# A change to a kernel

A Trainium2 kernel in Tile. Each change is traced through the code before it is run; then its result is given, and at the end why.

## The inputs

From the reference program:

~~~python
D_MODEL = 1024
BATCH = 1
SEQ = 1024
DEPTH = 1
PLE_DIM = 256
NSA_HEADS = 8
NSA_KV_GROUPS = 2
NSA_REP = NSA_HEADS // NSA_KV_GROUPS
NSA_HEAD_DIM = 64
NSA_WIDTH = NSA_HEADS * NSA_HEAD_DIM
CMP_BLOCK = 32
CMP_STRIDE = 16
SEL_BLOCK = 64
N_SEL = 16
WINDOW = 512
SEL_Q_CHUNK = 16
MLA_HEADS = 8
Q_LORA = 256
KV_LORA = 128
QK_NOPE = 64
QK_ROPE = 32
V_DIM = 64
MLA_WIDTH = MLA_HEADS * V_DIM
ROPE_THETA = 10000.0
MAX_POS_OFFSET = 4096
D_FF = 2816
CONV_WIDTH = 3
Q_BLOCK = 128
EPS = 1e-6
NEG = -1e30
BIG = 1e9
IN_SIZES = (NSA_WIDTH, 6 * NSA_KV_GROUPS * NSA_HEAD_DIM, 3 * NSA_HEADS, Q_LORA, KV_LORA, QK_ROPE, 2 * D_MODEL)
N_IN = NSA_WIDTH + 6 * NSA_KV_GROUPS * NSA_HEAD_DIM + 3 * NSA_HEADS + Q_LORA + KV_LORA + QK_ROPE + 2 * D_MODEL
kernel_name = 'hybrid_nsa_mla_gated_convffn_ple'
~~~

The reference program's inputs, by name, type and shape:

~~~text
x: float32 [1, 1024, 1024]
p: float32 [1, 1, 1024, 256]
positions: int32 [1, 1024]
g_pre_mix: float32 [1, 1024]
w_in: float32 [1, 1024, 3768]
nsa_pos_k: float32 [1, 32, 64]
nsa_pos_v: float32 [1, 32, 64]
nsa_ck_w1: float32 [1, 2048, 64]
nsa_ck_b1: float32 [1, 64]
nsa_ck_w2: float32 [1, 64, 64]
nsa_cv_w1: float32 [1, 2048, 64]
nsa_cv_b1: float32 [1, 64]
nsa_cv_w2: float32 [1, 64, 64]
mla_g_q: float32 [1, 256]
mla_w_uq: float32 [1, 256, 768]
mla_g_kv: float32 [1, 128]
mla_w_ukv: float32 [1, 128, 1024]
w_br_nsa: float32 [1, 512, 1024]
w_br_mla: float32 [1, 512, 1024]
w_o: float32 [1, 1024, 1024]
g_post_mix: float32 [1, 1024]
g_pre_ffn: float32 [1, 1024]
w_up: float32 [1, 1024, 5632]
w_conv: float32 [1, 3, 5632]
b_conv: float32 [1, 5632]
w_down: float32 [1, 2816, 1024]
g_post_ffn: float32 [1, 1024]
w_ple: float32 [1, 256, 1024]
w_ple_gate: float32 [1, 1024, 1024]
g_ple: float32 [1, 1024]
~~~

## The kernel

This version passes the check below. Parts that the changes do not touch are left out, as marked.

~~~python
import math
from contextlib import ExitStack
import concourse.bass as bass
import concourse.tile as tile
from concourse import mybir
from concourse._compat import with_exitstack
F32 = mybir.dt.float32
F32R = mybir.dt.float32r
BF = mybir.dt.bfloat16
AF = mybir.ActivationFunctionType
OP = mybir.AluOpType
AX = mybir.AxisListType
PSUM = bass.MemoryType.PSUM
DRAM = bass.MemoryType.DRAM
T = 1024
D = 1024
NT = T // 128
NK = D // 128
EPS = 1e-6
NEG = -1e30
FF = 2816
NF = FF // 128
N_IN = 3768
INV_FREQ = [1.0, 0.5623413324356079, 0.3162277638912201, 0.17782793939113617,
            0.10000000149011612, 0.05623413249850273, 0.03162277489900589,
            0.017782794311642647, 0.009999999776482582, 0.005623413249850273,
            0.003162277629598975, 0.0017782794311642647, 0.0010000000474974513,
            0.000562341301701963, 0.0003162277571391314, 0.00017782794020604342]
def dap(t, off, dims):
    return bass.AP(tensor=t.tensor, offset=t.offset + off, ap=[list(d) for d in dims])
def f32(a):
    return a.bitcast(F32)
class Item:
# ... lines 34 to 40 stand in the diff
        self.items, self.n_load, self.n_split, self.pos = [], 0, 0, 0
        self.parts = None
        self.part_bufs = 2
    def add(self, item):
        self.items.append(item)
        return item
    def _load(self):
# ... lines 48 to 54 stand in the diff
        shape = [int(n) for n in it.src.shape[1:]]
        if len(shape) == 2:
            dst = dst.rearrange("p (a b) -> p a b", b=shape[1])
        if len(shape) == 3:
            dst = dst.rearrange("p (a b c) -> p a b c", b=shape[1], c=shape[2])
            for j in range(shape[1]):
                self.nc.sync.dma_start(dst[:, :, j], it.src[:, :, j])
# ... lines 62 to 68 stand in the diff
        it = self.items[self.n_split]
        raw = it.raw[:it.parts, :it.cols]
        if it.custom:
            if it.alloc is None:
                return False
            it.alloc(raw)
        elif it.alloc is None and self.parts is None:
            return False
        else:
            if it.alloc is not None:
                hi, lo = it.alloc()
            else:
                hi = self.parts([128, 1024], F32R, "whi", bufs=self.part_bufs)
                lo = self.parts([128, 1024], F32R, "wlo", bufs=self.part_bufs)
                hi, lo = hi[:it.parts, :it.cols], lo[:it.parts, :it.cols]
            nc.scalar.activation(hi, raw, AF.Copy)
            nc.vector.tensor_sub(lo, raw, f32(hi))
            it.hl = (hi, lo)
        self.n_split += 1
        return True
    def splits(self, upto):
        while self.n_split < min(upto, len(self.items)):
            self.loads()
# ... lines 92 to 99 stand in the diff
        self.loads()
    def get(self, ahead=1):
        i = self.pos
        self.splits(i + 1)
        self.pos += 1
        self.splits(i + 1 + ahead)
        return self.items[i].hl
def attend(units, fills):
    t, start = 0.0, []
    for u in units:
        start.append(t)
        t += len(u.T)
    start.append(t)
    ev, last = [], -20.0
    for k, u in enumerate(units):
        lo = start[k - u.back + 1] if k >= u.back else -20.0
        lo = max(lo, last, start[k] - 24.0)
        if u.after is not None:
            lo = max(lo, start[k - 1] + u.after)
        last = max(start[k] - 8.0, lo + 1.0)
        if u.hook is not None:
            ev.append((start[k] + u.at, -1, u.hook))
        for j, f in enumerate(u.S):
            ev.append((lo + (last - lo) * (j + 0.5) / len(u.S), 0, f))
        for j, fs in enumerate(u.T):
            for d, f in enumerate(fs):
                ev.append((start[k] + j + d * 1.0, 1 + len(fs) - d, f))
    for a, da, b, db, fs in fills:
        t0, t1 = start[a] + da, start[b] + db
        for j, f in enumerate(fs):
            ev.append((t0 + (t1 - t0) * (j + 0.5) / len(fs), 9, f))
    for _, _, f in sorted(ev, key=lambda e: e[:2]):
        f()
@with_exitstack
def tile_hybrid_layer(ctx: ExitStack, tc: tile.TileContext, x, p, positions, g_pre_mix, w_in,
                      nsa_pos_k, nsa_pos_v, nsa_ck_w1, nsa_ck_b1, nsa_ck_w2, nsa_cv_w1, nsa_cv_b1,
                      nsa_cv_w2, mla_g_q, mla_w_uq, mla_g_kv, mla_w_ukv, w_br_nsa, w_br_mla, w_o,
                      g_post_mix, g_pre_ffn, w_up, w_conv, b_conv, w_down, g_post_ffn, w_ple,
                      w_ple_gate, g_ple, out):
    nc = tc.nc
    class Pool:
        def __init__(self, name, **kw):
            self.es = ExitStack()
            if kw.get("space") is not DRAM:
                kw.setdefault("reuse_waits", "tile")
            self.pool = self.es.enter_context(tc.tile_pool(name=name, bufs=1, **kw))
        def __call__(self, shape, dt, name, bufs=1):
# ... lines 147 to 152 left out
    W = Weights(nc, wpool, 3)
    def mm3(ps, lh, ll, rh, rl, start, stop, more=False):
        nc.tensor.matmul(ps, lh, rh, start=start, stop=False, skip_group_check=more)
        nc.tensor.matmul(ps, lh, rl, start=False, stop=False, skip_group_check=more)
        nc.tensor.matmul(ps, ll, rh, start=False, stop=stop, skip_group_check=more)
    def split_evac(hi, lo, ps):
        nc.scalar.activation(hi, ps, AF.Copy)
        nc.vector.tensor_sub(lo, ps, f32(hi))
    def split_pool(hi, lo, src, g=1):
        nc.scalar.activation(hi, src, AF.Copy)
        (nc.gpsimd if g else nc.vector).tensor_tensor(lo, src, f32(hi), op=OP.subtract)
    def bcast_row(t, n):
        return dap(t, 0, [[0, 128], [1, n]])
    ident = consts([128, 128], F32, "ident")
    nc.gpsimd.memset(ident, 1.0)
    nc.gpsimd.affine_select(ident, ident, pattern=[[1, 128]], compare_op=OP.is_equal, fill=0.0,
                            base=0, channel_multiplier=-1)
    identb = consts([128, 128], BF, "identb")
    nc.gpsimd.tensor_copy(identb, ident)
    mdiag = consts([128, 128], BF, "mdiag")
    nc.gpsimd.memset(mdiag, 0.0)
    nc.gpsimd.affine_select(mdiag, mdiag, pattern=[[-1, 128]], compare_op=OP.is_ge, fill=NEG,
                            base=0, channel_multiplier=1)
    mfar = consts([128, 128], BF, "mfar")
    nc.gpsimd.memset(mfar, 0.0)
    nc.gpsimd.affine_select(mfar, mfar, pattern=[[1, 128]], compare_op=OP.is_ge, fill=NEG,
                            base=-1, channel_multiplier=-1)
    mcmp = consts([128, NT, 64], BF, "mcmp")
    nc.gpsimd.memset(mcmp, 0.0)
    nc.gpsimd.affine_select(mcmp, mcmp, pattern=[[128, NT], [-16, 64]], compare_op=OP.is_ge,
                            fill=NEG, base=-31, channel_multiplier=1)
    stat = consts([128, 64], F32, "stat")
    gates = consts([128, NT, 24], F32, "gates")
    wcT = consts([128, 4, 2 * NF], F32, "wcT")
    mhalf = consts([128, 2], F32, "mhalf")
    nc.gpsimd.memset(mhalf, -0.5)
    def rsqrt(st):
        nc.gpsimd.tensor_scalar(st, st, EPS, None, op0=OP.add)
        nc.gpsimd.tensor_tensor(st, st, mhalf[:, :int(st.shape[1])], op=OP.pow)
    def in_cols(c0, n=128):
        return dap(w_in, c0, [[N_IN, 128], [128 * N_IN, NK], [1, n]])
    items1 = [W.add(Item(dap(w_in, 1280 + 2 * c * 128 * N_IN, [[N_IN, 128], [128 * N_IN, 2], [1, 440]]),
                         880, custom=True)) for c in range(4)]
    W.add(Item(in_cols(1720), 1024))
    uq_items = [W.add(Item(dap(mla_w_uq, k * 128 * 768, [[768, 128], [1, 768]]), 768, custom=True))
                for k in range(2)]
    ukv_item = W.add(Item(dap(mla_w_ukv, 0, [[1024, 128], [1, 1024]]), 1024, custom=True))
    NM = 3
    for c0 in [1720 + 128 * m for m in range(1, NM)] + [512, 640, 768, 1024]:
        W.add(Item(in_cols(c0), 1024))
    for c in range(2):
        W.add(Item(dap(w_in, 896 + 4 * c * 128 * N_IN,
                       [[N_IN, 128], [128 * N_IN, 4], [256, 2], [1, 128]]), 1024))
    for c0 in [0, 128, 256, 384] + [1720 + 128 * m for m in range(NM, 16)]:
        W.add(Item(in_cols(c0), 1024))
# ... lines 208 to 216 stand in the diff
        chunks.append(range(n, n + size))
        n += size
    assert n == NF
    down_items = [[[W.add(Item(dap(w_down, f * 128 * D, [[D, 128], [1, D]]), D, custom=True)),
                    W.add(Item(g_d[f][:, :], T, custom=True))] for f in fs] for fs in chunks]
    wpg_items = [W.add(Item(dap(w_ple_gate, k * 128 * D, [[D, 128], [1, D]]), D, custom=True)) for k in range(NK)]
    ple_items = [W.add(Item(dap(w_ple, k * 128 * D, [[D, 128], [1, D]]), D, custom=True)) for k in range(2)]
    def into(hi, lo):
        return lambda raw: split_evac(hi, lo, raw)
    def take(items):
        W.splits(W.pos + len(items))
        W.pos += len(items)
    gm_d = dram([16, 128, T], F32, "gm_d")
    x2_d = dram([NT, 128, D], F32, "x2_d")
    q_d = dram([8, 2, 96, T], F32, "q_d")
    k_d = dram([4, 2, 128, T], F32, "k_d")
    kr_d = dram([2, 32, T], F32, "kr_d")
    v_d = dram([8, NT, 128, 128], F32, "v_d")
    ps1 = Pool("ps1", space=PSUM)
    def bank():
        return ps1([128, 512], F32, "pT", bufs=3)
    def two_banks():
        return ps1([128, 2, 512], F32, "sc", bufs=2)
    hp = Pool("hp", side="right")
    hh, hl = [None, None], [None, None]
    for c in (1, 0):
        hh[c], hl[c] = hp([128, NK, 512], F32R, f"hh{c}"), hp([128, NK, 512], F32R, f"hl{c}")
    def tok(a, k, t):
        return a[t // 4][:, k, (t % 4) * 128:(t % 4 + 1) * 128]
    W.parts = Pool("wparts", side="right")
    gmp = Pool("gmp", side="right")
    a0 = Pool("a0", side="right")
    cth, ctl = a0([128, 3, T], F32R, "cth"), a0([128, 3, T], F32R, "ctl")
    a1 = Pool("a1", side="right")
    gpm = a1([128, D], F32, "gpm")
    w1h, w1l = a1([128, NK, 440], F32R, "w1h"), a1([128, NK, 440], F32R, "w1l")
    xts = {}
    def load_x(t):
        xts[t] = a1([128, D], F32, "xt", bufs=5)
        nc.sync.dma_start(xts[t], x[0, t * 128:(t + 1) * 128, :])
    posi = a1([8, 128], mybir.dt.int32, "posi")
    gqk = a1([128, 384], F32, "gqk")
    load_x(0)
    nc.sync.dma_start(posi, dap(positions, 0, [[128, 8], [1, 128]]))
    nc.sync.dma_start(gpm, bcast_row(g_pre_mix, D))
    W.loads()
    W.fetch(items1[3], a1, "xt", 5)
# ... lines 264 to 268 left out
    for c, it in enumerate(items1):
        it.alloc = (lambda c: lambda raw: split_evac(
            w1h[:, 2 * c:2 * c + 2], w1l[:, 2 * c:2 * c + 2],
            raw.rearrange("p (a b) -> p a b", b=440)))(c)
    def prep(t):
# ... lines 274 to 277 left out
        ps = two_banks().rearrange("p a (b m) -> p (a b) m", m=128)
        ts = slice((t % 4) * 128, (t % 4 + 1) * 128)
        n = NK if t else 4
        for b in range(0, NK, n):
            cs = slice(b * 128, (b + n) * 128)
# ... lines 283 to 286 left out
            split_evac(hh[t // 4][:, b:b + n, ts], hl[t // 4][:, b:b + n, ts], ps[:, b:b + n])
# ... lines 288 to 292 left out
        ps = bank()
# ... lines 294 to 305 left out
    for i, f in enumerate(INV_FREQ):
# ... lines 307 to 311 left out
    nc.vector.tensor_scalar(kk, ang, 1.0 / (2.0 * math.pi), 12582912.0, op0=OP.mult, op1=OP.add)
    nc.vector.tensor_scalar(kk, kk, 12582912.0, None, op0=OP.subtract)
# ... lines 314 to 316 left out
    for c in (c1, c2, c3):
        nc.vector.scalar_tensor_tensor(ang, kk, -c, ang, op0=OP.mult, op1=OP.add)
# ... lines 319 to 322 left out
    nc.vector.tensor_scalar(kk, kk, -1.0, 0.5 * math.pi, op0=OP.mult, op1=OP.add)
# ... lines 324 to 328 left out
    def tok1(t):
        ps = bank()
        for k in range(NK):
            mm3(ps[:, :440], tok(hh, k, t), tok(hl, k, t), w1h[:, k], w1l[:, k], k == 0, k == NK - 1)
# ... lines 333 to 352 left out
    def tok1_tr(t):
        ts = slice(t * 128, (t + 1) * 128)
        ps = bank().rearrange("p (a b) -> p a b", b=128)
# ... lines 356 to 362 left out
    def fproj2(evacs):
        wts = [[a.rearrange("p (k m) -> p k m", m=128) for a in W.get(ahead=int(j == 0))]
               for j in range(len(evacs))]
        for c in range(2):
            cs = slice(c * 512, (c + 1) * 512)
            for (wh, wl), evac in zip(wts, evacs):
                ps = bank()
                for k in range(NK):
                    mm3(ps, wh[:, k], wl[:, k], hh[c][:, k], hl[c][:, k], k == 0, k == NK - 1)
# ... lines 372 to 374 left out
    def merge_evac(m):
        hold = {}
        def run(c, cs, ps):
            if c == 0:
                hold["t"] = gmp([128, T], F32, "gms", bufs=2)
# ... lines 380 to 396 left out
    def ukv_split(raw):
        r = raw.rearrange("p (h s d) -> p s h d", s=2, d=64)
        split_evac(wkh, wkl, r[:, 0])
        split_evac(wvh, wvl, r[:, 1])
    for k, it in enumerate(uq_items):
        it.alloc = into(wuh[:, k], wul[:, k])
    ukv_item.alloc = ukv_split
    take(uq_items + [ukv_item])
    def mla_q(t):
        ts = slice(t * 128, (t + 1) * 128)
        qm = a2([128, 8, 96], F32, "qm", bufs=2)
        for hf in range(2):
            ps = bank()
            hs = slice(hf * 384, (hf + 1) * 384)
# ... lines 411 to 425 left out
    def mla_qt(t, qm):
        ts = slice(t * 128, (t + 1) * 128)
        ps = two_banks().rearrange("p a (b m) -> p (a b) m", m=128)
# ... lines 429 to 433 left out
    def mla_v(t):
        ts = slice(t * 128, (t + 1) * 128)
        ps = bank()
# ... lines 437 to 441 left out
    def mla_k(pr, c):
        cs = slice(c * 512, (c + 1) * 512)
        ps = bank()
        wh, wl = (w[:, 2 * pr:2 * pr + 2].rearrange("p h d -> p (h d)") for w in (wkh, wkl))
# ... lines 446 to 448 left out
        nc.sync.dma_start(k_d[pr].rearrange("n p t -> p n t")[:, :, cs], f32(kx))
# ... lines 450 to 462 left out
    KA = [[kv([128, T], F32R, f"KA{b}{g}") for g in range(2)] for b in range(2)]
    KB = [[kv([128, T], F32R, f"KB{b}{g}") for g in range(2)] for b in range(2)]
# ... lines 465 to 472 left out
    kcT = [cp([128, T], F32, f"kcT{n}") for n in range(2)]
    for n in range(2):
        fproj(lambda c, cs, ps, n=n: nc.scalar.activation(kcT[n][:, cs], ps, AF.Copy))
    kbs, w1s, b1s = [], [], []
    def cmp_build(n):
# ... lines 478 to 483 left out
        nc.scalar.dma_start(w1t, dap(w1, 0, [[64, 128], [128 * 64, 16], [1, 64]]))
# ... lines 485 to 487 left out
        nc.scalar.dma_start(b1t, dap(b1, 0, [[1, 64], [1, 1]]))
        ps = bank()
# ... lines 490 to 493 left out
        for g in range(2):
            for par in range(2):
                src = kcT[n][g * 64:(g + 1) * 64, :]
                src = bass.AP(tensor=src.tensor, offset=src.offset + par,
                              ap=[list(src.ap[0]), [2, 16], [16, 63]])
                pp = posT[g * 64:(g + 1) * 64, par:32:2]
                nc.vector.tensor_tensor(kb[par * 64:(par + 1) * 64, :, g * 63:(g + 1) * 63], src,
                                        pp[:, :, None].to_broadcast([64, 16, 63]), op=OP.add)
        kbs.append(kb), w1s.append(w1t), b1s.append(b1t)
    def cmp_mm(n):
        ps = bank()
# ... lines 505 to 508 left out
        ps = bank()
# ... lines 510 to 518 left out
    def k_evac(b):
        def run(c, cs, ps):
            for g in range(2):
                gs = slice(g * 64, (g + 1) * 64)
# ... lines 523 to 526 left out
    jrow = cp([1, T], F32, "jrow")
    nc.gpsimd.iota(jrow, pattern=[[1, T]], base=0, channel_multiplier=0, allow_small_or_imprecise_dtypes=True)
    for b in range(2):
# ... lines 530 to 537 left out
        nc.gpsimd.tensor_scalar(KBc[b][0:1, :], jrow[:, 0:64], 16.0, 31.0, op0=OP.mult, op1=OP.add)
# ... lines 539 to 551 left out
    w2 = [[a.rearrange("p (k m) -> p k m", m=256) for a in W.get(ahead=1 - j)] for j in range(2)]
    for t in range(NT):
        ps = bank()
        for k in range(NK):
            mm3(ps[:, :256], tok(hh, k, t), tok(hl, k, t), w2[k // 4][0][:, k % 4], w2[k // 4][1][:, k % 4],
                k == 0, k == NK - 1)
# ... lines 558 to 561 left out
    def q_evac(f):
        def run(c, cs, ps):
            for s in range(2):
                h = 2 * f + s
                hs = slice(s * 64, (s + 1) * 64)
                nc.scalar.activation(QA[c][0:64, h], ps[hs], AF.Copy, scale=0.125)
                nc.vector.scalar_tensor_tensor(QA[c][64:128, h], ps[hs], 0.125, f32(QA[c][0:64, h]),
                                               op0=OP.mult, op1=OP.subtract)
# ... lines 570 to 593 left out
    def q_form(i, g):
        qb = QB[i % 2][g]
        if i < 6:
            nc.gpsimd.tensor_tensor(qb[32:33], f32(qb[32:33]), inc[32:33, g, :, None].to_broadcast([1, 4, 128]),
                                    op=OP.add)
        nc.gpsimd.tensor_scalar(qb[64:128], f32(q_part(0, 64, i, slice(4 * g, 4 * g + 4))),
# ... lines 600 to 603 left out
        hook, at, after = None, 0.0, None
    def segments(n):
        return [(0, 256)] if n == 128 else [(0, n)] if n <= 512 else [(0, n // 2), (n // 2, n // 2)]
    def row_max(u, r, ps, n):
        segs = segments(n)
        src = ps[:, :len(segs), :min(segs[0][1], n)]
        nc.vector.tensor_reduce(u.nm[:, r:r + 1], src, axis=AX.XY, op=OP.max, negate=True)
        return src
    def row_exp(u, r, dst, src):
        nc.scalar.activation(dst.rearrange("p (a b) -> p a b", b=int(src.shape[2])), src,
# ... lines 614 to 618 left out
    def front(u, key, cols, a, m=128):
# ... lines 620 to 622 left out
        tq = PL["tq"]
# ... lines 624 to 627 left out
    def back(u, key, oT, v, a, first, last):
        ph, pl = u.hold.pop(key)
        nc.tensor.matmul(oT[:, a:], v, ph, start=first, stop=False)
# ... lines 631 to 634 left out
    def nsa_unit(i, g, b):
# ... lines 636 to 642 left out
        def c_step():
# ... lines 644 to 652 left out
            nc.vector.tensor_tensor(pc, ps, mx[:, :, None].to_broadcast([128, 4, 64]),
                                    op=OP.subtract)
            nc.scalar.activation(pc, pc, AF.Exp)
            nc.vector.tensor_reduce(sums, pc, axis=AX.X, op=OP.add)
# ... lines 657 to 661 left out
        def s_step(r):
            def run():
                if r == 0:
                    P_tag[0] ^= b == 1
                    P = hp([128, 4, T], F32, "hl0" if b == 2 else ("hl1", "hh1")[P_tag[0]])
# ... lines 667 to 669 left out
                for si, (o, w) in enumerate(segs):
# ... lines 671 to 676 left out
                for si, (o, w) in enumerate(segs):
                    nc.tensor.matmul(ps[:, si, :w], q_part(0, 128, i, 4 * g + r), KA[b - 1][g][:, k0 + o:k0 + o + w],
                                     start=False, stop=True)
                src = row_max(u, r, ps, n)
                pv = u.P[r][:, :n]
                row_exp(u, r, pv, src)
# ... lines 683 to 686 left out
        def s_group(r0, n_r):
            rs = range(r0, r0 + n_r)
            def run():
# ... lines 690 to 692 left out
                for r in rs:
# ... lines 694 to 697 left out
                    else:
                        u.P[r] = PL["pS"]([128, 512], F32, "pS", bufs=6)
# ... lines 700 to 702 left out
                for j in range(n_r // 2):
                    pair = (j, j + n_r // 2)
                    for r in pair:
                        nc.tensor.matmul(ps[:, r, :w], qb[:, r0 + r], KB[b - 1][g][:, :w], start=True, stop=False)
                    for r in pair:
                        nc.tensor.matmul(ps[:, r, n - 128:n], identb, mdiag, start=False, stop=False)
                    for r in pair:
# ... lines 710 to 722 left out
        if b == 0:
            u.S = [c_step]
        elif i >= 4:
            u.S = [s_step(r) for r in range(4)]
        else:
            n_r = 2 if i > 1 else 4
            u.S = [s_group(r, n_r) for r in range(0, 4, n_r)]
        if b == 1:
            u.S.insert(0, lambda: q_form(i, g))
# ... lines 732 to 743 left out
        def o_out():
# ... lines 745 to 747 left out
            tq = PL["tq"]
# ... lines 749 to 755 left out
            lt = slice((i % 4) * 128, (i % 4 + 1) * 128)
            split_pool(*(a[:, 2 * g:2 * g + 2, lt] for a in on[i // 4]), osum)
        u.back = 6 if b == 1 and i >= 4 else 3
        u.T = [(t_front(j), t_back(j)) for j in ([0] if b == 0 else range(n // 128))]
# ... lines 760 to 763 left out
    PL = {"pS": None}
    visits = [(0, 0, 1)] + [(h, 1, 1) for h in range(1, 8)] + [(h, 0, 0) for h in range(1, 8)]
    def mla_load(v):
        h, q0_, full = visits[v]
        n = T if full else 512
        qs = slice(512 * q0_, n)
        if v < 2:
            st[v] = hp([128, 4, T], F32R, ("hh1", "hl1")[v])
            nc.sync.dma_start(f32(st[v][64:96, 2:4]), kr_d.rearrange("n p t -> p n t"))
        tl = st[v % 2]
        vm = PL["vm"]([128, NT, 128], F32R, "vm", bufs=2)
# ... lines 775 to 779 left out
    def mla_unit(v, qd):
# ... lines 781 to 784 left out
        def s_step(i):
            def run():
# ... lines 787 to 793 left out
                isl = slice(i * 128, (i + 1) * 128)
                n = (i + 1) * 128
                if i < 4:
                    u.P[i] = PL["pS"]([128, 512], F32, "pS", bufs=6)
                else:
                    u.P[i] = PL["pL"]([128, T], F32, "pL", bufs=7)
                segs = segments(n)
                ps = two_banks()
                for si, (o, w) in enumerate(segs):
                    ks = slice(o, o + w)
                    nc.tensor.matmul(ps[:, si, :w], qh[:, isl], kl[:, ks], start=True, stop=False)
                    nc.tensor.matmul(ps[:, si, :w], ql[:, isl], kh[:, ks], start=False, stop=False)
# ... lines 806 to 808 left out
                    nc.tensor.matmul(ps[:, si, :w], qh[:, isl], kh[:, ks], start=False, stop=True)
                src = row_max(u, r, ps, n)
                pv = u.P[i][:, :n]
                row_exp(u, r, pv, src)
                nc.gpsimd.tensor_scalar(pv, pv, u.sums[:, r:r + 1], 1.0, op0=OP.mult, op1=OP.mult)
            return run
        u.S = [s_step(i) for i in range(i0, i0 + 4)]
        def t_front(kb):
            return lambda: front(u, kb, lambda r: u.P[i0 + r][:, kb * 128:(kb + 1) * 128], max(kb - i0, 0))
        def t_back(kb):
            def run():
# ... lines 820 to 823 left out
                if last:
                    tq = PL["tq"]
                    tmp = tq([64, 4, 128], F32, "otmp")
                    nc.scalar.activation(tmp, u.oT[64:128], AF.Copy)
                    hs = slice(h % 2 * 64, h % 2 * 64 + 64)
# ... lines 829 to 833 left out
        u.T = [(t_front(kb), t_back(kb)) for kb in range(i0 + 4)]
        return u
    def merges_14_15(c):
        for (wh, wl), gms in zip(mw, mg):
            ps = bank()
            for k in range(NK):
                mm3(ps, wh[:, k], wl[:, k], hh[c][:, k], hl[c][:, k], k == 0, k == NK - 1)
            nc.scalar.activation(gms[:, c * 512:c * 512 + 512], ps, AF.Sigmoid if c else AF.Copy)
    def last_merges():
# ... lines 843 to 846 left out
        W.parts.close()
        W.parts = None
        PL["tq"] = Pool("tq", side="right")
        PL["pS"] = Pool("pS", side="right")
    def half_b():
        q1.close()
        PL["vm"] = Pool("vm", side="right")
        PL["dp"] = Pool("dp", side="right")
        mla_load(0)
    def start_c():
# ... lines 857 to 859 left out
        PL["wp"] = Pool("wparts", side="left")
        PL["om"] = Pool("om", side="left")
        for c in (1, 0):
            OM[c] = [PL["om"]([128, 4, 512], F32R, f"om{n}{c}") for n in "hl"]
        PL["pL"] = Pool("cP", side="left")
    mw = [[a.rearrange("p (k m) -> p k m", m=128) for a in W.get(ahead=1 - j)] for j in range(2)]
    mg = [gmp([128, T], F32, "gms", bufs=2) for _ in range(2)]
    merges_14_15(1)
    first, second = nsa_units((7, 6, 5, 4)), nsa_units((3, 2, 1, 0))
    mla = ([mla_unit(0, 0), mla_unit(0, 1)] + [mla_unit(v, 1) for v in range(1, 8)]
           + [mla_unit(v, 0) for v in range(8, 15)])
    first[0].hook, first[0].at = last_merges, -9.0
    second[0].hook, second[0].at = half_b, 1.0 + 0.5
    mla[0].hook, mla[0].at = start_c, 1.0 + 0.5
    mla[1].after = mla[0].at + 0.1
    def half(c):
        return slice(c * 512, (c + 1) * 512)
    for it in br_items:
        it.alloc = lambda: [PL["dp"]([128, 512], F32R, n, bufs=2) for n in ("dh", "dl")]
    mh, ml = {}, {}
    def branch(b, f, c, new_bank):
        src, h = (on, OM)[b], {}
        def step(k):
            def run():
                dp = PL["dp"]
                if k == 0:
                    if b and not f:
                        mh[c], ml[c] = (hp([128, NK, 512], F32R, f"h{n}{1 - c}") for n in "hl")
                    h["g"] = [(dp if c or not b else PL["dq"])([128, 512], F32, f"g{n}", bufs=(1, 2)[n] if c or not b else 2)
# ... lines 889 to 893 left out
                    h["w"] = [a.rearrange("p (k m) -> p k m", m=128) for a in W.get()]
                    h["ps"] = new_bank()
                (wh, wl), ps, g = h["w"], h["ps"], h["g"]
                mm3(ps, wh[:, k], wl[:, k], src[c][0][:, k], src[c][1][:, k], k == 0, k == 3)
                if k < 3:
                    return
                nc.vector.tensor_mul(g[b], g[b], ps)
                if b:
                    (nc.gpsimd if c else nc.vector).tensor_tensor(g[0], g[0], g[1], op=OP.add)
                    split_evac(mh[c][:, f], ml[c][:, f], g[0])
                else:
                    nc.sync.dma_start(gm_d[f][:, half(c)], g[0])
            return run
        return [step(k) for k in range(4)]
    def branches(b, c, new_bank):
        return [s for f in range(NK) for s in branch(b, f, c, new_bank)]
    units = first + second + mla
    nb, nf = len(first), len(first) + len(second)
    def prefetch():
        for j, it in enumerate(wo_items[:4]):
            W.fetch(it, PL["wp"], ("whi", "wlo")[j % 2], 2)
    def end_long():
        PL["pL"].close()
        PL["dq"] = Pool("dq", side="left")
    for it in br_items[24:]:
        it.alloc = lambda: [PL["dq"]([128, 512], F32R, n, bufs=3) for n in ("dh", "dl")]
    lag = 1.0 + 0.5
    attend(units, [(nf + 9, 0.0, nf + 9, 0.1, [prefetch]), (nf + 9, lag, nf + 9, lag, [end_long]),
                   (nb, 3.0, nf, 4.0, branches(0, 1, bank)),
                   (nf, 5.0, nf + 9, 0.0, branches(0, 0, bank)),
                   (nf + 9, 2.0, len(units), 2.0, branches(1, 1, bank))])
    for n in ("dp", "vm", "pS", "tq"):
        PL[n].close()
    wop = Pool("wop", side="right")
    wo = {k: (wop([128, D], F32R, f"woh{k}"), wop([128, D], F32R, f"wol{k}")) for k in range(NK - 1)}
    for k, it in enumerate(wo_items[:7]):
        it.alloc = into(*wo[k]) if k >= 2 else (lambda k: lambda raw: split_pool(*wo[k], raw))(k)
    ps1.close()
    ps2 = Pool("ps2", space=PSUM)
    def big():
        return ps2([128, 2, 512], F32, "big", bufs=3)
    def one():
        return ps2([128, 512], F32, "one", bufs=2)
    for f in branches(1, 0, one):
        f()
# ... lines 939 to 944 stand in the diff
    for j in range(3):
        nc.sync.dma_start(wc_raw[:, j], dap(w_conv, j * 2 * FF, [[128, 2 * NF], [1, 128]]))
    nc.sync.dma_start(wc_raw[:, 3], dap(b_conv, 0, [[128, 2 * NF], [1, 128]]))
    def conv_weights():
        ps = one()
        for j in range(4):
            nc.tensor.transpose(ps[:, j * 44:(j + 1) * 44], wc_raw[:, j], ident[:44, :44])
        nc.vector.tensor_copy(wcT, ps[:, :176].rearrange("p (j f) -> p j f", f=44))
    gpo, gpf = d2([128, D], F32, "gpo"), d2([128, D], F32, "gpf")
    nc.sync.dma_start(gpo, bcast_row(g_post_mix, D))
    nc.sync.dma_start(gpf, bcast_row(g_pre_ffn, D))
    wo[7] = wo7
    wo_items[7].alloc = into(*wo[7])
    take(wo_items)
    def norm_stat(src, junk, n):
        s_ = stat[:, n:n + 1]
# ... lines 961 to 1004 stand in the diff
        c, lt = t // 4, slice(t % 4 * 128, t % 4 * 128 + 128)
        ts = slice(t * 128, (t + 1) * 128)
        xt = d2([128, D], F32, "xt", bufs=2)
        nc.sync.dma_start(xt, x[0, ts, :])
        ps = big()
        for k in range(NK):
            for hf in range(2):
                hs = slice(hf * 512, (hf + 1) * 512)
                mm3(ps[:, hf], mh[c][:, k, lt], ml[c][:, k, lt], wo[k][0][:, hs], wo[k][1][:, hs], k == 0, k == NK - 1)
        yt = d2([128, D], F32, "yt", bufs=2)
        s_ = norm_stat(flat(ps), yt, 32 + t)
        nc.vector.scalar_tensor_tensor(yt, flat(ps), s_, gpo, op0=OP.mult, op1=OP.mult)
        nc.vector.tensor_add(xt, xt, yt)
        nc.sync.dma_start(x2_d[t], xt)
        s_ = norm_stat(xt, yt, 40 + t)
        nc.vector.scalar_tensor_tensor(yt, xt, s_, gpf, op0=OP.mult, op1=OP.mult)
        if t == 5:
# ... lines 1022 to 1028 stand in the diff
    tp = Pool("tp", side="right")
    BB = {n: [tp([128, 4, 512], F32R, n + tag) for tag in "hl"] for n in ("T2", "T3", "T4")}
    BB["B11"] = mh[0][:, lo_k], ml[0][:, lo_k]
    BB["B21"] = mh[0][:, hi_k], ml[0][:, hi_k]
    BB["B22"] = mh[1][:, hi_k], ml[1][:, hi_k]
    BB["B12"] = BB["T1"] = mh[1][:, lo_k], ml[1][:, lo_k]
    takes = dict(P1="B11", P2="B21", P3="B22", P4="T4", P5="T1", P6="T2", P7="T3")
    ep = Pool("ep", side="left")
    CC = [[ep([128, T + 2], F32, f"C{i}{s}") for s in range(2)] for i in range(2)]
    for i in range(2):
# ... lines 1039 to 1045 stand in the diff
            sum_ = W.parts([128, 2, 512], F32, tag, bufs=2)
            for op, b in rest:
                eng.tensor_tensor(sum_, first, b, op=op)
                first = sum_
            return sum_
# ... lines 1051 to 1070 stand in the diff
        wh, wl = WT.pop(n)
        bh, bl = BB[takes[SEQ[n][1]]]
        for k in range(4):
            mm3(ps, wh[:, k], wl[:, k], bh[:, k], bl[:, k], not more and k == 0, k == 3, more)
    def conv_pieces(f, C):
# ... lines 1076 to 1082 stand in the diff
            nc.vector.scalar_tensor_tensor(u[s], C[s][:, 2 - sh:2 - sh + T], wcT[:, 2 - sh, ch:ch + 1], u[s],
                                           op0=OP.mult, op1=OP.add)
        def gelu():
            nc.scalar.activation(u[0], u[0], AF.Gelu_apprx_tanh)
# ... lines 1087 to 1095 stand in the diff
            for h, name in enumerate((("B11", "B21"), ("B12", "B22"))[c]):
                (wh, wl), (bh, bl) = W0[s][h], BB[name]
                for k in range(4):
                    mm3(X[s][:, c], wh[:, k], wl[:, k], bh[:, k], bl[:, k], h == k == 0, h == 1 and k == 3)
                if c == 0:
                    prep(2 * s + h)
    for s in range(2):
        nc.scalar.activation(CC[0][s][:, 2:], flat(X[s]), AF.Copy)
    t_blocks()
    pieces = conv_pieces(0, CC[0])
    for f in range(1, NF):
        C = CC[f % 2]
        X = big()
        for s in range(7):
            n = 7 * (f - 1) + s
            pr = SEQ[n][1]
            if pr == "P1":
                product(X[:, 0], n)
            elif pr == "P2":
                product(X[:, 0], n, more=True)
            elif pr == "P5":
                product(X[:, 1], n)
            elif pr == "P3" and f > 1:
                product(X[:, 1], n, more=True)
            elif pr == "P3":
                first = one()
                product(first, n)
            elif pr == "P6":
                six = one()
                product(six, n)
            elif pr == "P7":
                seven = one()
                product(seven, n)
# ... lines 1129 to 1134 stand in the diff
                e1 = ep([128, 512], F32, "e1")
                nc.scalar.activation(e1, X[:, 0], AF.Copy)
            elif pr == "P2":
                nc.scalar.activation(C[0][:, low], X[:, 0], AF.Copy)
            elif pr == "P3" and f > 1:
                nc.vector.tensor_tensor(C[0][:, high], X[:, 1], U2, op=OP.add)
            elif pr == "P3":
                e3 = ep([128, 512], F32, "U3")
                nc.scalar.activation(e3, first, AF.Copy)
            elif pr == "P6":
                U2 = ep([128, 512], F32, "U2")
                nc.vector.tensor_tensor(U2, six, e1, op=OP.add)
                if f == 1:
                    nc.vector.tensor_tensor(C[0][:, high], X[:, 1], U2, op=OP.add)
                    nc.vector.tensor_tensor(C[0][:, high], C[0][:, high], e3, op=OP.add)
# ... lines 1150 to 1155 stand in the diff
        pieces = conv_pieces(f, C)
    for runs in pieces:
        for run in runs:
            run()
    for pl in (ep, ring, tp, hp):
        pl.close()
    yp = Pool("yp", side="left")
    yacc = yp([128, NT, D], F32, "yacc")
    gA = Pool("gA", side="left")
    gB = Pool("gB", side="right")
    for c, its in enumerate(down_items):
        pool, bufs = (W.parts, 2) if c == 0 else (gA, 3) if c % 2 else (gB, 4)
        for it_w, it_g in its:
            if c == 0:
                make = [(lambda: (W.parts([128, D], F32R, "whi", bufs=2), W.parts([128, D], F32R, "wlo", bufs=2)))] * 2
            else:
                make = [(lambda pool=pool, bufs=bufs, w=w: (pool([128, D], F32R, w + "h", bufs=bufs),
                                                            pool([128, D], F32R, w + "l", bufs=bufs))) for w in "dg"]
            for it, m in zip((it_w, it_g), make):
                def run(raw, it=it, m=m):
                    it.hl = m()
                    split_evac(*it.hl, raw)
                it.alloc = run
    def down(c, per_tile):
        ops = [[W.get(ahead=0) for _ in range(2)] for _ in chunks[c]]
        for t in range(NT):
            ts = slice(t * 128, (t + 1) * 128)
            ps = big()
            for hf in range(2):
                hs = slice(hf * 512, (hf + 1) * 512)
                for j, ((wh, wl), (gh, gl)) in enumerate(ops):
                    mm3(ps[:, hf], gh[:, ts], gl[:, ts], wh[:, hs], wl[:, hs], j == 0, j == len(ops) - 1)
            if c == 0:
                nc.scalar.activation(yacc[:, t], flat(ps), AF.Copy)
            else:
                nc.vector.tensor_add(yacc[:, t], yacc[:, t], flat(ps))
            per_tile(t)
    for c in range(len(chunks) - 1):
        m = 2 * len(chunks[c + 1])
        down(c, lambda t: W.splits(W.pos + (t + 1) * m // NT))
    gB.close()
    wgp = Pool("wgp", side="right")
    wg = [(wgp([128, D], F32R, f"wgh{k}"), wgp([128, D], F32R, f"wgl{k}")) for k in range(6)]
    fp = Pool("fp", side="right")
    gfo, gpl = fp([128, D], F32, "gfo"), fp([128, D], F32, "gpl")
    nc.sync.dma_start(gfo, bcast_row(g_post_ffn, D))
    nc.sync.dma_start(gpl, bcast_row(g_ple, D))
    for k in (6, 7):
        wg.append((W.parts([128, D], F32R, "whi", bufs=2), W.parts([128, D], F32R, "wlo", bufs=2)))
    for k, it in enumerate(wpg_items):
        it.alloc = into(*wg[k])
# ... lines 1207 to 1210 left out
    def fprep(t):
# ... lines 1212 to 1216 left out
        xh, xl = fp([128, NK, 128], F32R, "xh", bufs=2), fp([128, NK, 128], F32R, "xl", bufs=2)
# ... lines 1218 to 1228 left out
    pth, ptl = pp([128, 2, T], F32R, "pth"), pp([128, 2, T], F32R, "ptl")
    for k, it in enumerate(ple_items):
        it.alloc = into(wlh[:, k], wll[:, k])
    take(ple_items)
    def ple_in(t):
        ps = one().rearrange("p (a b) -> p a b", b=128)
        for k in range(2):
            nc.tensor.transpose(ps[:, k], praw[:, t, k * 128:(k + 1) * 128], ident)
        ts = slice(t * 128, (t + 1) * 128)
# ... lines 1238 to 1241 left out
    for t in range(NT):
        ts = slice(t * 128, (t + 1) * 128)
        xh, xl = X3T.pop(t)
        last = t == NT - 1
        pe, ps = big(), big()
        def ple_mm():
            for hf in range(2):
                hs = slice(hf * 512, (hf + 1) * 512)
                for k in range(2):
                    mm3(pe[:, hf], pth[:, k, ts], ptl[:, k, ts], wlh[:, k, hs], wll[:, k, hs], k == 0, k == 1)
        def gate_mm(k, hf):
            hs = slice(hf * 512, (hf + 1) * 512)
            mm3(ps[:, hf], xh[:, k], xl[:, k], wg[k][0][:, hs], wg[k][1][:, hs], k == 0, k == NK - 1)
# ... lines 1255 to 1259 left out
        if not last:
            for k in range(NK):
# ... lines 1262 to 1275 left out
        else:
            s3 = stat[:, 61:64]
            parts = [slice(0, 512), slice(512, 768), slice(768, D)]
            for n, hs in enumerate(parts):
                for k in range(NK):
                    mm3(flat(ps)[:, hs], xh[:, k], xl[:, k], wg[k][0][:, hs], wg[k][1][:, hs], k == 0, k == NK - 1)
# ... lines 1282 to 1286 left out
            nc.vector.tensor_reduce(s3[:, 0:1], s3, axis=AX.X, op=OP.add)
            s_ = s3[:, 0:1]
            rsqrt(s_)
            for hs in (slice(0, 512), slice(512, D)):
                nc.vector.scalar_tensor_tensor(X3[t][:, hs], gt[:, hs], s_, X3[t][:, hs], op0=OP.mult, op1=OP.add)
                nc.sync.dma_start(out[0, ts, hs], X3[t][:, hs])
    for pl in (pp, yp, W.parts, fp, wgp, ps2, dram, wpool, consts):
        pl.close()
_INS = ['x', 'p', 'positions', 'g_pre_mix', 'w_in', 'nsa_pos_k', 'nsa_pos_v', 'nsa_ck_w1', 'nsa_ck_b1',
        'nsa_ck_w2', 'nsa_cv_w1', 'nsa_cv_b1', 'nsa_cv_w2', 'mla_g_q', 'mla_w_uq', 'mla_g_kv', 'mla_w_ukv',
        'w_br_nsa', 'w_br_mla', 'w_o', 'g_post_mix', 'g_pre_ffn', 'w_up', 'w_conv', 'b_conv', 'w_down',
        'g_post_ffn', 'w_ple', 'w_ple_gate', 'g_ple']
_OUTS = [((1, 1024, 1024), 'float32')]
def kernel(**inputs):
# ... lines 1301 to 1309 left out
    for i, (shape, dtype) in enumerate(_OUTS):
        dt = mybir.dt.from_np(np.dtype(dtype))
        args.append(nc.dram_tensor(f"out_{i}_dram", shape, dt, kind="ExternalOutput").ap())
# ... lines 1313 to 1316 left out
~~~

## The check

Each version is built for the chip and then run in the instruction-level simulator with its race detector on. The run must end, and the outputs must be finite and agree with the reference within bounds. A version can fail by a data race, a semaphore race, a deadlock, NaN or inf, wrong values, a read of memory that it has not written, or a refusal by the build. The simulator fills memory that was never written with NaN and refuses most reads of bytes that still belong to an earlier tile. Tile gives a tile its slot at its first write; tiles of one tag take their slots in the order in which the code first writes them, while other ready work may be reordered; a deadlock over slots is found when the kernel is built.

## Change 1, to the kernel above

~~~diff
--- before.py
+++ after.py
@@ -34,7 +34,8 @@
     def __init__(self, src, cols, parts=128, alloc=None, custom=False):
         self.src, self.cols, self.parts = src, cols, parts
         self.alloc, self.custom = alloc, custom
-        self.raw = self.hl = None
+        self.raw = self.hl = self.home = None
+        self.ahead = 0
 class Weights:
     def __init__(self, nc, pool, raw_bufs):
         self.nc, self.pool, self.raw_bufs = nc, pool, raw_bufs
@@ -48,7 +49,7 @@
         it = self.items[self.n_load]
         self.n_load += 1
         if it.raw is None:
-            self.fetch(it, self.pool, "wraw", self.raw_bufs)
+            self.fetch(it, *(it.home or (self.pool, "wraw", self.raw_bufs)))
     def fetch(self, it, pool, tag, bufs):
         it.raw = pool([128, 1024], F32, tag, bufs=bufs)
         dst = it.raw[:it.parts, :it.cols]
@@ -62,7 +63,9 @@
         else:
             self.nc.sync.dma_start(dst, it.src)
     def loads(self):
-        while self.n_load < len(self.items) and self.n_load < self.n_split + self.raw_bufs:
+        while self.n_load < len(self.items):
+            if self.n_load >= self.n_split + self.raw_bufs + self.items[self.n_load].ahead:
+                break
             self._load()
     def _split(self):
         nc = self.nc
@@ -92,8 +95,6 @@
             if not self._split():
                 break
         self.loads()
-    def raw(self, j=0):
-        return self.items[self.n_split + j].raw[:128, :1024].rearrange("p (k m) -> p k m", m=128)
     def done(self):
         self.n_split += 1
         self.pos += 1
@@ -208,9 +209,8 @@
     br_items = [W.add(Item(dap(w, f * 128, [[D, 128], [128 * D, 4], [1, 128]]), 512))
                 for w in (w_br_nsa, w_br_mla) for _ in range(2) for f in range(NK)]
     wo_items = [W.add(Item(dap(w_o, k * 128 * D, [[D, 128], [1, D]]), D, custom=True)) for k in range(NK)]
-    for f in range(NF):
-        for off in (0, FF):
-            W.add(Item(dap(w_up, off + f * 128, [[2 * FF, 128], [128 * 2 * FF, NK], [1, 128]]), 1024, custom=True))
+    up_pairs = [[W.add(Item(dap(w_up, off + f * 128, [[2 * FF, 128], [128 * 2 * FF, NK], [1, 128]]), 1024, custom=True))
+                 for off in (0, FF)] for f in range(NF)]
     g_d = [dram([128, T], F32, f"g_d{f}") for f in range(NF)]
     chunks, n = [], 0
     for size in (1, 2, 3, 3, 3, 3, 4, 3):
@@ -939,6 +939,9 @@
     for pl in (PL["dq"], PL["om"]):
         pl.close()
     ring = Pool("ring", side="left")
+    for i, it in enumerate(it for its in up_pairs for it in its):
+        it.ahead = int(i > 2)
+        it.home = (ring, "wraw", 1) if i % 4 == 3 else None
     wo7 = PL["wp"]([128, D], F32R, "whi", bufs=2), PL["wp"]([128, D], F32R, "wlo", bufs=2)
     d2 = Pool("d2", side="left")
     wc_raw = d2([2 * NF, 4, 128], F32, "wc_raw")
@@ -961,44 +964,54 @@
         nc.scalar.activation(junk, src, AF.Square, scale=1.0 / 32.0, accum_out=s_)
         rsqrt(s_)
         return s_
-    def transposed(src, hi, lo):
+    T1 = []
+    def transposed(src, hi, lo, lt=None):
         for b in range(2):
             ps = one().rearrange("p (a b) -> p a b", b=128)
             for j in range(4):
                 k = b * 4 + j
                 nc.tensor.transpose(ps[:, j], src[:, k * 128:(k + 1) * 128], ident)
             split_evac(hi[:, 4 * b:4 * b + 4], lo[:, 4 * b:4 * b + 4], ps)
+            if lt is None or b:
+                continue
+            if not T1:
+                T1.extend(PL["wp"]([128, 2, 512], F32, tag, bufs=2) for tag in ("whi", "wlo"))
+            for j in range(2):
+                ks = slice(2 * j, 2 * j + 2)
+                nc.vector.tensor_tensor(T1[j][:, :, lt], f32(mh[1][:, ks, lt]), ps[:, ks], op=OP.subtract)
+                nc.vector.tensor_tensor(T1[j][:, :, lt], T1[j][:, :, lt], f32(ml[1][:, ks, lt]), op=OP.add)
     def flat(ps):
         return ps.rearrange("p a b -> p (a b)")
     lo_k, hi_k = slice(0, 4), slice(4, 8)
     block = dict(P1="A11", P2="A12", P3="S4", P4="A22", P5="S1", P6="S2", P7="S3")
     SEQ = [(f, p, block[p]) for f in range(1, NF)
-           for p in (("P1", "P6", "P5", "P7", "P2", "P3", "P4") if f > 1 else ("P1", "P2", "P3", "P5", "P6", "P7", "P4"))]
+           for p in (("P1", "P6", "P7", "P5", "P2", "P4", "P3") if f > 1 else ("P1", "P2", "P3", "P5", "P6", "P7", "P4"))]
     WT, SS = {}, {}
     RING = 4
     def halves(src):
         hl = [ring([128, 4, 128], F32R, tag, bufs=RING) for tag in ("rh", "rl")]
         split_evac(*hl, src)
         return hl
+    def pair(f):
+        return [it.raw.rearrange("p (k m) -> p k m", m=128) for it in up_pairs[f]]
+    def block_sum(f, i):
+        a, v = pair(f)
+        out_ = SS[f, i] = ring([128, 4, 128], F32, f"S{i}")
+        first, second, op = ((v[:, lo_k], v[:, hi_k], OP.add), (SS.get((f, 0)), a[:, lo_k], OP.subtract),
+                             (a[:, lo_k], v[:, lo_k], OP.subtract), (a[:, hi_k], SS.get((f, 1)), OP.subtract))[i]
+        nc.vector.tensor_tensor(out_, first, second, op=op)
     def prep(n):
         if n >= len(SEQ):
             return
         f, _, name = SEQ[n]
-        a, v = (W.raw(0), W.raw(1)) if name != "A22" else (None, W.raw(0))
-        if f not in SS:
-            SS.clear()
-            S = SS[f] = [ring([128, 4, 128], F32, f"S{i}") for i in range(4)]
-            nc.vector.tensor_tensor(S[0], v[:, lo_k], v[:, hi_k], op=OP.add)
-            nc.vector.tensor_tensor(S[1], S[0], a[:, lo_k], op=OP.subtract)
-            nc.gpsimd.tensor_tensor(S[2], a[:, lo_k], v[:, lo_k], op=OP.subtract)
-            nc.gpsimd.tensor_tensor(S[3], a[:, hi_k], S[1], op=OP.subtract)
-        WT[n] = halves(SS[f][int(name[1]) - 1] if name[0] == "S" else
+        a, v = pair(f)
+        WT[n] = halves(SS[f, int(name[1]) - 1] if name[0] == "S" else
                        a[:, lo_k] if name == "A11" else a[:, hi_k] if name == "A12" else v[:, hi_k])
         if name in ("A12", "A22"):
             W.done()
     W0 = {}
     def prep0(s):
-        raw = W.raw()
+        raw = pair(0)[s]
         W0[s] = halves(raw[:, lo_k]), halves(raw[:, hi_k])
         W.done()
     for t in (4, 5, 6, 7, 0, 1, 2, 3):
@@ -1022,7 +1035,7 @@
             conv_weights()
         if t in (1, 2):
             prep0(t - 1)
-        transposed(yt, mh[c][:, :, lt], ml[c][:, :, lt])
+        transposed(yt, mh[c][:, :, lt], ml[c][:, :, lt], None if c else lt)
     for pl in (d2, wop):
         pl.close()
     W.parts = PL["wp"]
@@ -1039,7 +1052,7 @@
         for s in range(2):
             nc.gpsimd.memset(CC[i][s][:, :2], 0.0)
     def t_blocks():
-        parts, t1, t2, b21 = [slice(0, 2), slice(2, 4)], {}, {}, {}
+        parts, t1, t2, b21 = [slice(0, 2), slice(2, 4)], T1, {}, {}
         def of(n, ks):
             return [f32(b[:, ks]) for b in BB[n]]
         def total(eng, tag, first, *rest):
@@ -1051,20 +1064,18 @@
         def put(n, ks, src):
             split_evac(BB[n][0][:, ks], BB[n][1][:, ks], src)
         for j, ks in enumerate(parts):
-            b21[j] = ep([128, 2, 512], F32, f"u{j}")
+            b21[j] = ep([128, 2, 512], F32, "u", bufs=3)
             nc.gpsimd.tensor_tensor(b21[j], *of("B21", ks), op=OP.add)
         for j, ks in enumerate(parts):
-            (b11h, b11l), (b12h, b12l) = of("B11", ks), of("B12", ks)
-            t1[j] = total(nc.vector, "whi", b12h, (OP.subtract, b11h), (OP.add, b12l), (OP.subtract, b11l))
             put("T1", ks, t1[j])
         for j, ks in enumerate(parts):
             b22h, b22l = of("B22", ks)
-            t2[j] = total(nc.vector, "wlo", b22h, (OP.subtract, t1[j]), (OP.add, b22l))
+            t2[j] = total(nc.vector, ("whi", "wlo")[j], b22h, (OP.subtract, t1[j]), (OP.add, b22l))
             put("T2", ks, t2[j])
             nc.gpsimd.tensor_tensor(b21[j], b21[j], t2[j], op=OP.subtract)
         for j, ks in enumerate(parts):
             b11h, b11l = of("B11", ks)
-            put("T3", ks, total(nc.vector, "whi", t2[j], (OP.subtract, b11h), (OP.subtract, b11l)))
+            put("T3", ks, total(nc.vector, ("whi", "wlo")[j], t2[j], (OP.subtract, b11h), (OP.subtract, b11l)))
         for j, ks in enumerate(parts):
             put("T4", ks, b21[j])
     def product(ps, n, more=False):
@@ -1076,7 +1087,7 @@
         u = {}
         def ident_(s):
             ch = s * NF + f
-            u[s] = ep([128, T], F32, f"u{s}")
+            u[s] = ep([128, T], F32, "u", bufs=3)
             nc.scalar.activation(u[s], C[s][:, 2:], AF.Identity, scale=wcT[:, 2, ch:ch + 1], bias=wcT[:, 3, ch:ch + 1])
         def tap(s, sh):
             ch = s * NF + f
@@ -1087,9 +1098,11 @@
         def out_():
             nc.vector.tensor_mul(u[1], u[0], u[1])
             nc.sync.dma_start(g_d[f][:, :], u[1])
-        return [[lambda: ident_(0), lambda: tap(0, 1)], [lambda: tap(0, 2), gelu, lambda: ident_(1)],
-                [lambda: tap(1, 1)], [], [lambda: tap(1, 2)], [out_], []]
+        return [[lambda: ident_(0), lambda: tap(0, 1)], [lambda: tap(0, 2), gelu], [lambda: ident_(1)],
+                [lambda: tap(1, 1)], [lambda: tap(1, 2)], [out_], []]
     low, high = slice(2, 514), slice(514, 1026)
+    for i in range(4):
+        block_sum(1, i)
     X = [big(), big()]
     for c in (1, 0):
         for s in range(2):
@@ -1129,6 +1142,8 @@
             else:
                 product(seven, n, more=True)
             prep(n + RING)
+            if s < 4 and f + 1 < NF:
+                block_sum(f + 1, s)
             for run in pieces[s]:
                 run()
             if pr == "P1":
@@ -1150,6 +1165,7 @@
             elif pr == "P7":
                 U3 = ep([128, 512], F32, "U3")
                 nc.vector.tensor_tensor(U3, seven, U2, op=OP.add)
+            if pr == ("P5" if f > 1 else "P7"):
                 nc.vector.tensor_tensor(C[1][:, high], X[:, 1], U3, op=OP.add)
             elif pr == "P4":
                 nc.vector.tensor_tensor(C[1][:, low], seven, U2, op=OP.add)
~~~

### Trace

1. The hunks in order.
- `Item` gains `home` and `ahead`.
- `_load` fetches into `it.home or (self.pool, "wraw", self.raw_bufs)`; `loads` widens its window by the item's `ahead`; `Weights.raw` goes.
- `up_pairs` keeps the 44 w_up items; each gets `ahead = int(i > 2)`, and those with i % 4 == 3 live in a new `ring` tag "wraw", bufs 1.
- `transposed` gains `lt` and builds T1 in tags "whi"/"wlo" from PSUM.
- `SEQ` is reordered for f > 1; `block_sum` replaces the block of four sums; `prep` and `prep0` use `pair`.
- `t_blocks` reads T1; the b21 and conv tiles share tag "u", bufs 3; T2 and T3 change tags.
- `conv_pieces` is regrouped; the evacuation of C[1] high moves from P7 to P5 for f > 1.

2. Raw slots. Is a slot refilled while its old item is still wanted? Item n loads when n < n_split + 4, so items through n−4 are done. Any four consecutive items hold one ring item and three wpool items, so the previous holder of n's slot is n−4 in both pools (item 4 replaces 0, 5 replaces 1, 7 replaces 3). At the tail, d0 loads when n_split is 42 and replaces item 40, d1 replaces 41, d2 replaces 42; item 43 is in `ring`. Every old holder is done first.

3. Is `home` set before item 3 loads? Until `wo_items[7].alloc = into(*wo[7])`, that custom item cannot split, so loads stop at wo7, up0 and up1. The `it.home` loop stands above that line. Item 3 therefore sees its home.

4. Is every raw tile present where `pair` needs it? `prep0(0)` at t = 1 needs items 0 and 1, loaded after wo7's split. After `prep0(1)` n_split is 2, so items 2 to 5 are loaded, and `block_sum(1, i)` has 2 and 3. In trip (f, s=0), `block_sum(f + 1, 0)` needs 2f+2 and 2f+3; with n_split at least 2f the window reaches 2f+3. For f = 1 that is 4 and 5. For f = 21, `f + 1 < NF` stops it.

5. Is a raw tile read after `done`? For f > 1, A12 is prepped at (f, 0) and A22 at (f, 1), since prep runs four ahead. The sums of f were all made at (f−1, 0..3). P3's prep at (f, 2) calls `pair(f)` after both are done, but only forms a view; its source is `SS[f, 3]`. For f = 1, A12 is n = 1, A22 is n = 6, and the sums precede both. No late read arises.

6. The S tags have one slot each. Is SS[f, i] overwritten too early?
- S0: read by `block_sum(f, 1)` and P5's prep at (f−1, 6); rewritten at (f, 0).
- S1: last read by P6's prep at (f−1, 4); rewritten at (f, 1).
- S2: read at (f−1, 5); rewritten at (f, 2).
- S3: P3's prep reads it at (f, 2); rewritten at (f, 3).
- For f = 1: S4 is prepped at n = 2, S1 at 3, S2 at 4 (trip s = 0), S3 at 5 (s = 1). S1's tile is rewritten at s = 1 after prep(4), S2's at s = 2 after prep(5).
The `prep(n + RING)` call stands before `block_sum`, which closes the tight cases. The four formulas equal the removed ones.

7. T1. Is mh[1] ready? The t order is 4 to 7 and then 0 to 3, and `None if c else lt` limits T1 to c = 0, so the normalised tokens 512–1023 are already written. `b` is 0, so `ps` holds features 0–511, which is B11 in fp32. T1[j][:, :, lt], mh[1][:, ks, lt] and ps[:, ks] are all [128, 2, 128]. VectorE takes one PSUM input and one SBUF input; the Trainium skill allows at most one from PSUM. Four trips fill all 512 columns. The value is B12 − B11, as before.

8. "whi"/"wlo" slots, two each. wo7 holds one of each, T1[j] the other, whose earlier holders are prefetched wo raws already split. T2[j] takes wo7's slot after the t loop's matmuls. T3[j] takes T1[j]'s slot; T1[j]'s last read is T2's `(OP.subtract, t1[j])`, earlier in the code. No slot needs a later instruction.

9. T1 overwrites B12 in place in `put("T1", ...)`. When is B12 last multiplied? In the X loop, and `t_blocks()` stands after it, so it is consumed first.

10. New product order for f > 1. P1 opens X[:,0], e1 copies it; U2 = P6 + e1; U3 = P7 + U2; P5 opens X[:,1], then C[1] high = X1 + U3; P2 adds to X0 giving C[0] low; P4 adds to `seven`, C[1] low = seven + U2; P3 adds to X1, C[0] high = X1 + U2. These are the old sums. Could another start flag clear the bits between? X0, X1, six and seven each occupy a whole 2 KiB bank, and P5's evacuation is traced before P3's matmuls and after P5's own `stop` at k == 3. The `elif pr == "P4"` now hangs on the new `if`, and P4 matches no earlier branch. For f = 1, P7 passes both tests, and e3 in tag "U3" is read at P6 before U3 takes the slot.

11. Tag "u": b21[0], b21[1], then u0, u1 per f. u0(f) replaces u1(f−2), u1(f) replaces u0(f−1), both finished by `out_` of the earlier f. `pieces` still has seven entries, and gelu, second tap and product keep their order.

12. Space in bytes, t loop: consts 4064, wpool 12288, wp 16384, ring 16384 + 8192 + 4096 = 28672, d2 26624, hp 65536, wop 57344. The sum is 210912 against about 208 KiB, leaving about 1,900. Main loop: 4064 + 12288 + 16384 + 28672 + 65536, tp 49152, and ep of 16512 + 12288 + 6144 = 34944. The sum is 211040, leaving about 1,800. Constants in left-out lines are not counted; the printed ones fit.

13. Weighing. No printed line gives a race, an early overwrite or a slot cycle. The riskiest new access is S3's rewrite at (f, 3), closed by P3's prep at (f, 2). What remains is the thin space margin with some lines unseen. The forecast is that the version passes.

Verdict before the run: it passes the check (chance of passing: 87 in 100).

### Result

The version passed the check. It also gave the right result on a Trainium2 chip.

## Why change 1 passed

A near version read memory that it had not written, or went out of bounds:

~~~text
RuntimeError: Attempt to read data for psum tensor big_10302 (id: 637) accessed memory that's potentially conflicting with
  - big_10000 (line 148, id: 631)
~~~

From that version to this one:

~~~diff
--- before.py
+++ after.py
@@ -1166,4 +1166,5 @@
                 U3 = ep([128, 512], F32, "U3")
                 nc.vector.tensor_tensor(U3, seven, U2, op=OP.add)
+            if pr == ("P5" if f > 1 else "P7"):
                 nc.vector.tensor_tensor(C[1][:, high], X[:, 1], U3, op=OP.add)
             elif pr == "P4":
~~~

The tightest place is the reordered `SEQ` for f > 1. `("P1", "P6", "P7", "P5", "P2", "P4", "P3")` puts P7 before P5, and only `product(X[:, 1], n)` at P5 opens the second bank of the new `X = big()`. At P7, only `X[:, 0]` has been written. `if pr == ("P5" if f > 1 else "P7"):` holds the read of `X[:, 1]` back until P5 has written it and U3 exists. For f = 1, P5 already precedes P7, so the evacuation stays at P7.

The near version lacked that line, so `nc.vector.tensor_tensor(C[1][:, high], X[:, 1], U3, op=OP.add)` ran under P7. Its message refuses a read of `big_10302` that conflicts with `big_10000`: bytes of a reused slot that the new tile had not written. The message does not name the instruction; the likely first case is f = 2, the first trip in the new order. The rule, that most reads of bytes still belonging to an earlier tile are refused, comes from the check's statement and the message. On a chip the near version would likely have added stale PSUM values (not run). The inserted `if` also starts a new chain, yet `elif pr == "P4"` still fires, since no earlier branch takes P4.

The trace in hindsight. Step 10 decided it: "P5 opens X[:,1], then C[1] high = X1 + U3" is the order whose absence the near version's message reports, and it also covers f = 1, where P7 passes both tests. One clause of step 4 is false: items 0 and 1 are not loaded after wo7's split. With n_split at wo7 and three raw slots the window already takes in wo7, up0 and up1, as step 3 says, and `splits` calls `self.loads()` before it splits wo7; only items 2 and 3 wait for that split. Step 6's last reason is also wrong: in every case listed there the last read of an S tile is in an earlier trip than its rewrite, so the order of `prep(n + RING)` and `block_sum` within a trip closes nothing. Neither slip changes the forecast. Recounted: the window of four raw items, the S rewrites at least one trip behind the last prep, the three "u" slots, and the sums 210912 and 211040 all hold. Step 12 left the constants in left-out lines uncounted; the successful build settles that margin. Step 13 named S3's rewrite as the riskiest access, whereas the near failure lay in the evacuation of `X[:, 1]`, which step 10 had already closed.

To carry over. When a change reorders products that open different banks of one PSUM tile, check for each evacuation that the product opening its bank comes earlier in every order the code uses, the first trip's separate order included.
